# A change to a kernel

A Trainium2 kernel in raw Bass. Each change is traced through the code before it is run; then its result is given, and at the end why.

## The inputs

From the reference program:

~~~python
D_MODEL = 1024
BATCH = 1
SEQ = 512
DEPTH = 2
DEC_BATCH = 8
DEC_SEQ = 16
PAST_LEN = 512
CHUNK = 64
N_MIXERS = 2
N_A_LAYERS = (DEPTH + 1) // 2
N_B_LAYERS = DEPTH // 2
A_HEADS = 16
A_HEAD_DIM = D_MODEL // A_HEADS
A_WIDTH = A_HEADS * A_HEAD_DIM
A_PAST_CHUNKS = 8
A_PAST = A_PAST_CHUNKS * CHUNK
A_BAND = A_PAST + CHUNK
REL_CLIP = 128
B_HEADS = 16
B_KV_HEADS = 4
B_HEAD_DIM = D_MODEL // B_HEADS
B_GROUP = B_HEADS // B_KV_HEADS
IDX_HEADS = 8
IDX_DIM = 64
TOPK_MAX = 256
B_QBLOCK = 64
B_Q = B_HEADS * B_HEAD_DIM
B_KV = B_KV_HEADS * B_HEAD_DIM
B_QI = IDX_HEADS * IDX_DIM
B_SPLITS = [B_Q, B_Q + B_KV, B_Q + 2 * B_KV, B_Q + 2 * B_KV + B_QI, B_Q + 2 * B_KV + B_QI + IDX_DIM]
B_IN = B_Q + 2 * B_KV + B_QI + IDX_DIM + IDX_HEADS
D_FF = 2816
ALPHA = (2.0 * DEPTH) ** 0.25
BETA = (8.0 * DEPTH) ** -0.25
LN_EPS = 1e-5
kernel_name = 'hybrid_streaming_encoder_step'
_drawn_inputs = setup_inputs
def setup_inputs(seed: int = 0) -> dict:
    key = jax.random.key(seed)
    ks = jax.random.split(key, 20)
    f32 = jnp.float32
    n_a_cache = min(A_PAST, PAST_LEN)
    def nrm(k, shape, scale):
        return jax.random.normal(k, shape, f32) * scale
    a_w_in = nrm(ks[8], (N_A_LAYERS, D_MODEL, 3 * A_WIDTH), D_MODEL ** -0.5)
    a_w_in = a_w_in.at[..., 2 * A_WIDTH:].multiply(BETA)
    b_w_in = nrm(ks[11], (N_B_LAYERS, D_MODEL, B_IN), D_MODEL ** -0.5)
    b_w_in = b_w_in.at[..., B_Q + B_KV:B_Q + 2 * B_KV].multiply(BETA)
    return {
        'x_prompt': nrm(ks[0], (BATCH, SEQ, D_MODEL), 1.0),
        'x_sample': nrm(ks[1], (DEC_BATCH, DEC_SEQ, D_MODEL), 1.0),
        'cache_a_k': nrm(ks[2], (N_A_LAYERS, DEC_BATCH, n_a_cache, A_HEADS, A_HEAD_DIM), 1.0),
        'cache_a_v': nrm(ks[3], (N_A_LAYERS, DEC_BATCH, n_a_cache, A_HEADS, A_HEAD_DIM), BETA),
        'cache_b_k': nrm(ks[4], (N_B_LAYERS, DEC_BATCH, PAST_LEN, B_KV_HEADS, B_HEAD_DIM), 1.0),
        'cache_b_v': nrm(ks[5], (N_B_LAYERS, DEC_BATCH, PAST_LEN, B_KV_HEADS, B_HEAD_DIM), BETA),
        'cache_b_idx': nrm(ks[6], (N_B_LAYERS, DEC_BATCH, PAST_LEN, IDX_DIM), 1.0),
        'ln_g': 1.0 + nrm(ks[7], (DEPTH, 3, D_MODEL), 0.02),
        'ln_b': nrm(ks[13], (DEPTH, 3, D_MODEL), 0.02),
        'ffn_w_gate': nrm(ks[14], (DEPTH, 2, D_MODEL, D_FF), D_MODEL ** -0.5),
        'ffn_w_up': nrm(ks[15], (DEPTH, 2, D_MODEL, D_FF), D_MODEL ** -0.5),
        'ffn_w_down': nrm(ks[16], (DEPTH, 2, D_FF, D_MODEL), BETA * D_FF ** -0.5),
        'a_w_in': a_w_in,
        'a_rel_bias': nrm(ks[9], (N_A_LAYERS, A_HEADS, 2 * REL_CLIP + 1), 0.5),
        'a_w_out': nrm(ks[10], (N_A_LAYERS, A_WIDTH, D_MODEL), BETA * A_WIDTH ** -0.5),
        'b_w_in': b_w_in,
        'b_w_out': nrm(ks[12], (N_B_LAYERS, B_Q, D_MODEL), BETA * B_Q ** -0.5),
    }
def setup_inputs(seed=0):
    import zlib
    import numpy as np
    out = dict(_drawn_inputs(seed))
    spreads = {}
    factors = {'cache_a_k': 3.735, 'cache_a_v': 2.944, 'a_rel_bias': 4.789}
    for name, (base, spread) in spreads.items():
        noise = np.random.default_rng([zlib.crc32(name.encode()), seed]).standard_normal(out[name].shape)
        drawn = base * np.exp(spread * noise) if base else spread * noise
        out[name] = __import__('jax').numpy.asarray(drawn.astype(out[name].dtype))
    for name, factor in factors.items():
        out[name] = (out[name] * factor).astype(out[name].dtype)
    return out
~~~

## The kernel

This version passes the check below. Parts that the changes do not touch are left out, as marked.

~~~python
from contextlib import ExitStack
import concourse.bass as bass
from concourse import mybir
from concourse.alu_op_type import AluOpType as ALU
ACT = mybir.ActivationFunctionType
F32 = mybir.dt.float32
F32R = mybir.dt.float32r
ds = bass.ds
P = 128
BIG = 1e30
TAKEN = -3e38
def row(t, i):
# ... lines 13 to 15 left out
def hybrid_encoder_step(nc, io):
    SEQ, D = io["x_prompt"].shape[1:]
    NB, NT = io["x_sample"].shape[:2]
    F = io["ffn_w_gate"].shape[3]
    PAST = io["cache_a_k"].shape[2]
    H, DH = io["cache_a_k"].shape[3:]
    KV = io["cache_b_k"].shape[3]
    IH = io["b_w_in"].shape[2] - D - 2 * KV * DH
    IH = (IH - DH) // (DH + 1)
    CLIP = (io["a_rel_bias"].shape[2] - 1) // 2
    KD = D // P
    QT = SEQ // P
    TT = QT + NB * NT // P
    T = TT * P
    TH = T // 2
# ... lines 31 to 46 left out
    NORM_OF = [0, 2, 3, 5]
# ... lines 48 to 53 left out
    SETS = DP // 2 + 1
    KH = KD // 2
    RING = 7
    FIRST = (0, 5, 3, 1, 2, 4, 6)
    X_OF = (0, 3, 4, 2, 5, 1, 6)
# ... lines 59 to 63 left out
    NSUM = KD - 2
# ... lines 65 to 67 left out
    def op_pair(kind, dp, j):
        if dp == 0:
            return 2 * FIRST.index(j) + kind
        at = ((0, RING + KD), (2 * RING + KD, 3 * RING + KD))[(dp - 1) % 2][kind]
        return 2 * RING + CYCLE * ((dp - 1) // 2) + at + j
    def op_down(g, d):
        return 2 * RING + CYCLE * g + (RING if g < SETS - 1 else 0) + d
    def load_pair(kind, dp):
        if dp == 0:
            return kind
        at = ((0, 1 + KH), (2 + KH, 3 + KH))[(dp - 1) % 2][kind]
        return 2 + (4 + KH) * ((dp - 1) // 2) + at
# ... lines 80 to 97 left out
    with ExitStack() as ctx:
        def sb(name, shape, dt=F32, c=ctx):
            return c.enter_context(nc.sbuf_tensor(name, shape, dt))
        def sem(name):
            return ctx.enter_context(nc.semaphore(name))
        def sems(name):
            return [sem(f"{name}{s}") for s in range(2)]
        xres = sb("xres", [P, KD, T])
        raw2 = sb("raw2", [P, 2, KD * 2 * P])
        wh4 = sb("wh4", [P, 4, KH * P], F32R)
        wl4 = sb("wl4", [P, 4, KH * P], F32R)
        raw = [raw2[:, s, 0:KD * P].rearrange("p (k c) -> p k c", c=P) for s in range(2)]
        wh, wl = ([w[:, 2 * s:2 * s + 2, :].rearrange("p a (k c) -> p (a k) c", c=P) for s in range(2)] for w in (wh4, wl4))
        ident = sb("ident", [P, P])
        one = sb("one", [P, P])
        eps = sb("eps", [P, 1])
        g_t = sb("g_t", [P, 6 * KD])
        b_t = sb("b_t", [P, 6 * KD])
        nat = sb("nat", [P, 2, T])
        big = sb("big", [P, 8, T])
        mx = sb("mx", [P, 2])
# ... lines 119 to 126 stand in the diff
        prob = [big[:, 2, :], big[:, 3, :]]
        prob_t = sq
        v_new = [big[:, 5, :], big[:, 4, :]]
        xnat = big[:, :, :].rearrange("p a n -> p (a n)").rearrange("p (j d) -> p j d", d=D)
        def quarters(i):
            return big[:, i:i + 2, :].rearrange("p a (c n) -> p (a c) n", c=2)
        c_buf = [quarters(2), quarters(0)]
        sil, hf = quarters(4), quarters(6)
        front = big[:, 0:4, :].rearrange("p a n -> p (a n)")
        back = big[:, 6:8, :].rearrange("p a n -> p (a n)")
        spare = nat[:, :, :].rearrange("p a n -> p (a n)")
        at_mx, at_sum, at_inv = (sb(n, [P, 4, 2]) for n in ("at_mx", "at_sum", "at_inv"))
        same_t = sb("same_t", [P, P])
        rep = sb("rep", [8, P])
        nslope = sb("nslope", [P, H])
        nslope_s = sb("nslope_s", [P, 2])
        nsl8 = sb("nsl8", [8, 2])
        frame = sb("frame", [P, 1])
        top8 = sb("top8", [P, 4, 8])
        R0 = 88064
        def layout(name, first, second, fill=True, third=()):
            with ExitStack() as c:
                got = [sb(n, s, d, c) for n, s, d in first]
                used = 0
                for n, s, d in first:
# ... lines 152 to 156 left out
                if not fill:
                    return got + [sb(n, s, d, c) for n, s, d in third]
                if used < R0:
                    sb(f"{name}_pad", [P, (R0 - used) // 4], F32, c)
                return got + [sb(n, s, d, c) for n, s, d in second]
# ... lines 162 to 169 left out
        xh, xl = layout("std", [("std_gap", [P, R0 // 4], F32)], [("xh", [P, KD, T], F32R), ("xl", [P, KD, T], F32R)])[1:]
        (a_qT, a_kT, a_v, a_kc_t, a_toep, a_bias_s, a_qb, a_kc, a_vc, a_pt) = layout(
            "a", [("a_qT", [P, KD, T], F32), ("a_kT", [P, KD, T], F32), ("a_v", [P, TT, D], F32),
                  ("a_kc_t", [P, 2, 4, NK], F32), ("a_toep", [P, 2, SEQ], F32),
                  ("a_bias_s", [P, 2, NK], F32), ("a_qb", [P, 2, P], F32)],
            [("a_kc", [P, 2, KT_, D // 2], F32), ("a_vc", [P, 2, KT_, D // 2], F32), ("a_pt", [P, 4, SEQ], F32)])
        (b_qT, b_kT, b_v, qiT, kiT, w_nat, dist, seen, b_mask_s, work, ki_c, ki_ct, lw, qib,
         b_kdup, b_kc_t, b_qb, b_kc, b_vc, b_pt) = layout(
            "b", [("b_qT", [P, KD, T], F32), ("b_kT", [P, 2, T], F32), ("b_v", [P, TT, KV * DH], F32),
                  ("qiT", [P, 4, T], F32), ("kiT", [P, T], F32), ("w_nat", [P, TT, IH], F32),
# ... lines 180 to 184 left out
        ps = ctx.enter_context(nc.psum_tensor("ps", [P, 8, 512], F32))
# ... lines 186 to 190 left out
        w_lo = sems("w_lo")
        mm_done = sems("mm_done")
        out_taken = sems("out_taken")
        f_raw = sems("f_raw")
        f_hi, f_lo, f_s, f_mm = (sem(n) for n in ("f_hi", "f_lo", "f_s", "f_mm"))
        f_snap, f_c11, f_c12, f_c22, f_c21 = (sem(n) for n in ("f_snap", "f_c11", "f_c12", "f_c22", "f_c21"))
        silu_done, h_done, h_hi, h_lo = (sem(n) for n in ("silu_done", "h_done", "h_hi", "h_lo"))
        f_dn, f_c12a = sem("f_dn"), sem("f_c12a")
        t_done, th_ready, tl_ready = (sem(n) for n in ("t_done", "th_ready", "tl_ready"))
        x_in = sems("x_in")
        ln_in = sem("ln_in")
        s_const = sem("s_const")
        zsum_done = sem("zsum_done")
# ... lines 204 to 210 stand in the diff
        rstd_done = sem("rstd_done")
        centred = sem("centred")
        scaled = sem("scaled")
        x_ready = sem("x_ready")
        xh_ready = sem("xh_ready")
        xl_ready = sem("xl_ready")
        s_ln = sem("s_ln")
        y_turned = sem("y_turned")
        y_copied = sem("y_copied")
        x_turned = sem("x_turned")
        nat_stored = sems("nat_stored")
        v_stored = sem("v_stored")
        nat_turned = sems("nat_turned")
# ... lines 224 to 322 left out
        def x_res(k):
            return xres[:, k, 0:TH] if k < KH else two(xres[:, k, :])
# ... lines 325 to 340 left out
        spread_ps = [flat[:, 2048:2048 + T], flat[:, 3072:3072 + T]]
# ... lines 342 to 368 left out
        def pipelined(e, lags, body, peel=0):
# ... lines 370 to 373 left out
            first = max((max(lags) + 1) // 2 * 2, peel)
            for t in range(first):
                step(t, t % 2, lambda d: t // 2 + d, lambda lag: t >= lag)
            with e.Fori(first // 2, NB) as b:
# ... lines 378 to 383 left out
        def _(sp):
            sp.dma_start(lnraw[:, 0, :], io["ln_g"].rearrange("l j (k p) -> (l j k) p", p=P)).then_inc(ln_in, 16)
            sp.dma_start(lnraw[:, 1, :], io["ln_b"].rearrange("l j (k p) -> (l j k) p", p=P)).then_inc(ln_in, 16)
            for half in range(2):
                c = slice(D // 2 * half, D // 2 * (half + 1))
                sp.dma_start(xnat[:, 0:TT - 1, c], io["x_prompt"].rearrange("o (j p) d -> p (o j) d", p=P)[:, :, c]).then_inc(x_in[half], 16)
                sp.dma_start(xnat[:, TT - 1, c], io["x_sample"].rearrange("b t d -> (b t) d")[:, c]).then_inc(x_in[half], 16)
# ... lines 391 to 402 left out
            def store_rows(i):
                r = STEP * i
                sp.dma_start(bass.AP(tensor=skewed.tensor, offset=r * (L_EXT + P + 1),
                                     ap=[[P * (L_EXT + P), H], [L_EXT + P + 1, STEP], [1, L_EXT]]),
                             tab[0:H, :].unsqueeze(1).to_broadcast([H, STEP, L_EXT])).then_inc(tab_stored, 16)
            def ffn(f, skip=0):
# ... lines 409 to 425 left out
                def down_step(g, d):
                    load = load_down(g, d)
                    first, tiles = set_tiles(g)
                    if d % 2 == 0:
                        space(load)
                        sp.dma_start(raw2[:, load % 2, 0:tiles * 2 * P].rearrange("p (k c) -> p k c", c=2 * P),
                                     wd[:, first:first + tiles, P * d:P * (d + 2)]).then_inc(f_raw[load % 2], 16)
# ... lines 433 to 448 left out
            def cached(m):
# ... lines 450 to 453 left out
                def unit(b, s, k):
                    waits = not isinstance(b, int) or b > 0
                    if k == 0:
                        if waits:
                            for bank in {kx_bank(m, s, p) for p in range(mix["pairs"])}:
                                p, ago = (2 + bank, 4) if m == 0 else (0, 1)
                                sp.wait_ge(kx_done[bank], kx_index(m, b, s, p) + (1 - ago))
# ... lines 461 to 475 left out
                def first():
# ... lines 477 to 481 left out
                return first, others
# ... lines 483 to 507 left out
            first, others = cached(0)
# ... lines 509 to 517 left out
            first()
# ... lines 519 to 525 left out
            q0, k0, v0, i0 = 0, D, D + KV * DH, D + 2 * KV * DH
# ... lines 527 to 559 left out
            first, others = cached(1)
            first()
# ... lines 562 to 565 left out
            for k in range(KD):
                sp.wait_ge(y_copied, k + 1)
                c = slice(P * k, P * (k + 1))
                store_tile(k % 2, P, io["y_prompt"][0, :, c].rearrange("(j p) c -> p j c", p=P),
                           io["y_sample"][:, :, c].rearrange("b t c -> (b t) c"))
            for s in range(2):
                sp.wait_ge(nat_stored[s], 32 * ([6, 5][s] + KD // 2))
        @block.gpsimd
        def _(pool):
            for s in range(2):
                pool.sem_inc(w_lo[s], 1)
            for s in (pnorm_done, pnorm_done):
                pool.sem_inc(s, 1)
# ... lines 579 to 585 stand in the diff
                pool.wait_ge(w_hi[s], n + 1)
                nc.gpsimd.tensor_tensor(wl[s][:, 0:kt, :], raw[s][:, 0:kt, :], wh[s][:, 0:kt, :].bitcast(F32),
                                        ALU.subtract).then_inc(w_lo[s], 1)
            def steps(base, count, kt, kt_next):
                if count > 1:
                    with pool.Fori(0, count - 1) as i:
                        for s in range(2):
                            split_low(s, i + (base + 1), kt)
                if kt_next:
                    for s in range(2):
                        split_low(s, base + count, kt_next)
            def x_low(base):
                for k in range(KD - 2):
                    pool.wait_ge(xh_ready, base + k + 1)
                    pool.wait_ge(x_ready, base + k + 1)
                    nc.gpsimd.tensor_tensor(xl[:, k, :], xres[:, k, :], xh[:, k, :].bitcast(F32),
                                            ALU.subtract).then_inc(xl_ready, 1)
            def x_low_blocks(base):
                for k in range(KD):
                    pool.wait_ge(xh_ready, base + k + 1)
                    pool.wait_ge(x_ready, base + k + 1)
                    nc.gpsimd.tensor_tensor(x_block(xbl, k), x_res(k), x_block(xbh, k).bitcast(F32),
                                            ALU.subtract).then_inc(xl_ready, 1)
# ... lines 609 to 632 left out
            def scale_probs(m, u):
# ... lines 634 to 636 left out
                for r in range(2):
                    pr = prob_buf(m, u, r)[:, 0:w]
                    nc.gpsimd.tensor_scalar(pr, pr, at_inv[:, u % 4, r:r + 1], 1.0, ALU.mult, ALU.mult).then_inc(at_normed, 1)
            def slope_bias(u):
# ... lines 641 to 644 left out
                for r in range(2):
                    h = 2 * t + r
                    nc.gpsimd.tensor_scalar(bias_buf(u, r)[:, 0:w], seen[:, off:off + w], nslope[:, h:h + 1], 1.0,
                                            ALU.mult, ALU.mult).then_inc(bias_ready, 1)
            def normalise(m):
                for u in range(UNITS_S):
# ... lines 651 to 655 left out
                    nc.gpsimd.tensor_scalar(pr, pr, rinv[:, u % 2:u % 2 + 1], 1.0, ALU.mult, ALU.mult).then_inc(pnorm_done, 1)
            def mask_bias(u, cg):
                pool.wait_ge(mask_loaded[u % 2], 16 * (u // 2 + 1))
                pool.wait_ge(score_done, cg + 1)
                nc.gpsimd.tensor_scalar(nat[:, u % 2, 0:NK], b_mask_s[:, u % 2, :], nslope_s[:, u % 2:u % 2 + 1], 1.0,
                                        ALU.mult, ALU.mult).then_inc(bias_ready, 1)
# ... lines 662 to 701 left out
                if u + 2 < NU:
                    slope_bias(u + 2)
            normalise(1)
            steps(b_out, B_OUT, KD, None)
            x_low_blocks(5 * KD)
        @block.scalar
        def _(act):
            def split_high(s, n, kt):
                act.wait_ge(raw_loaded[s], n * 16 + 16)
                act.wait_ge(mm_done[s], n + 1)
                nc.scalar.activation(wh[s][:, 0:kt, :], raw[s][:, 0:kt, :], ACT.Copy).then_inc(w_hi[s], 1)
            def square_of(n, d, norm):
                act.wait_ge(out_taken[d % 2], n + 2)
# ... lines 715 to 720 stand in the diff
                        d = 2 * i + s
                        if i < DOWN - 1:
                            split_high(s, base + i + 1, KD)
                        elif s == 0:
                            high(f, 0)
                        else:
                            for q in range(1, 5):
                                high(f, q)
                        square_of(base + i, d, norm)
                for q in range(5, RING):
                    high(f, q)
            def high(f, q):
                a, x, j = operand[q]
# ... lines 734 to 754 left out
            def ffn(f, finish):
# ... lines 756 to 788 left out
                def late_h(q):
                    a, dp, j = operand[q]
                    if a == 1 and j == 6:
                        high_h(f, dp)
                def down_step(g, d):
                    q = op_down(g, d)
                    act.wait_ge(f_mm, OPS * f + q + 1)
                    if q + RING < OPS:
                        high(f, q + RING)
                    if g == SETS - 1:
                        L = NORM_OF[f]
                        act.wait_ge(f_dn, KD * (SETS * f + g) + d + 1)
                        act.wait_ge(h_lo, DP * (f + 1))
# ... lines 802 to 807 stand in the diff
                def finish(d):
                    if d >= KD - 2:
                        s = d - (KD - 2)
                        act.wait_ge(f_mm, OPS * f + OPS - 1 + s)
                        split_high(s, n, KD)
                return finish
            def to_ffn(f):
                def finish(d):
                    for q in {3: (0,), 4: (1,), 5: (2,), 6: (3, 4), 7: (5, 6)}.get(d, ()):
# ... lines 817 to 826 stand in the diff
                    if split:
                        src = sq[:, k % 2, 0:TH] if k < KH else two(sq[:, k % 2, :])
                        nc.scalar.activation(x_block(xbh, k), src, ACT.Identity, scale=g, bias=b).then_inc(xh_ready, 1)
                    elif not last:
                        nc.scalar.activation(xh[:, k, :], sq[:, k % 2, :], ACT.Identity, scale=g, bias=b).then_inc(xh_ready, 1)
                    nc.scalar.activation(xres[:, k, :], sq[:, k % 2, :], ACT.Identity, scale=g, bias=b).then_inc(x_ready, 1)
                    if last and k >= 1:
                        y_out(k - 1)
                if last:
                    y_out(KD - 1)
            def y_out(k):
                act.wait_ge(y_turned, k + 1)
                act.wait_ge(nat_stored[k % 2], 32 * ([6, 5][k % 2] + k // 2))
# ... lines 840 to 854 left out
            def exps(cg, s, w):
# ... lines 856 to 858 left out
                nc.scalar.activation(prob[s][:, 0:w], score[s][:, 0:w], ACT.Exp, bias=mx[:, s:s + 1], scale=-1.0,
                                     accum_out=rsum[:, s:s + 1]).then_inc(exp_done, 1)
            def prompt(m):
                for u in range(NU + 4):
                    if u < NU:
                        U, w = m * NU + u, P * (u % QT + 1)
                        for r in range(2):
# ... lines 866 to 869 left out
                            nc.scalar.activation(pr, pr, ACT.Exp, bias=at_mx[:, u % 4, r:r + 1], scale=-1.0,
# ... lines 871 to 916 left out
            for k in range(KD):
# ... lines 918 to 923 left out
                nc.scalar.activation(xres[:, k, :], src, ACT.Copy).then_inc(x_ready, 1)
# ... lines 925 to 978 left out
        def _(dve):
            def slopes():
                dve.wait_ge(const_b, 19 + H)
                for s in range(2):
                    if s:
                        dve.wait_ge(slope_mm, 1)
                    nc.vector.tensor_tensor_reduce(out=top8[0:8, s, :], in0=ident[0:8, 0:8], in1=nslope[0:8, 8 * s:8 * s + 8],
                                                   scale=1.0, scalar=0.0, op0=ALU.mult, op1=ALU.add,
                                                   accum_out=nsl8[:, s:s + 1]).then_inc(slope_mm, 1)
                dve.wait_ge(slope_mm, 3)
                nc.vector.tensor_copy(nslope_s[:], ps[:, 5, 0:2]).then_inc(s_const, 1)
            def add_stats(L, d, taken, count):
                if d < KD - 1:
                    dve.wait_ge(taken, count)
                    if d:
                        if d > 1:
                            dve.wait_ge(zsum_done, NSUM * L + d - 1)
                        nc.vector.tensor_tensor(zsum, xres[:, 0, :] if d == 1 else zsum, xres[:, d, :],
                                                ALU.add).then_inc(zsum_done, 1)
                        dve.wait_ge(sq_done, L * KD + d + 1)
                        if d > 1:
                            dve.wait_ge(qsum_done, NSUM * L + d - 1)
                        nc.vector.tensor_tensor(qsum, sq[:, 0, :] if d == 1 else qsum, sq[:, d % 2, :],
                                                ALU.add).then_inc(qsum_done, 1)
            def down(base, norm, f):
                for i in range(DOWN):
                    for s in range(2):
                        d, z = 2 * i + s, xres[:, 2 * i + s, :]
                        if i == DOWN - 1:
                            sums(f, s, 0)
# ... lines 1009 to 1012 left out
                        nc.vector.scalar_tensor_tensor(out=two(z), in0=two(z), scalar=ALPHA, in1=out2(s),
                                                       op0=ALU.mult, op1=ALU.add).then_inc(out_taken[s], 1)
                        add_stats(norm, d, out_taken[s], base + i + 2)
            def sums(f, kind, dp):
                load = load_pair(kind, dp)
                n = 4 * (2 * DP * f + pair_no(kind, dp))
                a11, a21, a12, a22 = (quarter_of(load, h, c) for h, c in ((0, 0), (0, 1), (1, 0), (1, 1)))
                s1, s2, s3, s4 = (sum_of(kind, dp, i) for i in range(4))
                dve.wait_ge(f_raw[load % 2], raw_count(f, load))
                if f or dp:
                    dve.wait_ge(f_lo, OPS * f + op_pair(kind, dp, 0) - 2)
                nc.vector.tensor_tensor(s1, a21, a22, ALU.add).then_inc(f_s, 1)
                nc.vector.tensor_tensor(s3, a11, a21, ALU.subtract).then_inc(f_s, 1)
                dve.wait_ge(f_s, n + 1)
                nc.vector.tensor_tensor(s2, s1, a11, ALU.subtract).then_inc(f_s, 1)
                dve.wait_ge(f_s, n + 3)
                nc.vector.tensor_tensor(s4, a12, s2, ALU.subtract).then_inc(f_s, 1)
            def low(f, q):
                dve.wait_ge(f_hi, OPS * f + q + 1)
                k = tiles_of(q)
                nc.vector.tensor_tensor(low_of(q)[:, 0:k, :], weights_of(q), high_of(q)[:, 0:k, :].bitcast(F32),
                                        ALU.subtract).then_inc(f_lo, 1)
            def diff(f, base, i):
                lo, hi = xres[:, 0:KH, :], xres[:, KH:KD, :]
# ... lines 1037 to 1041 left out
                nc.vector.tensor_tensor(tt[:, i, :, :], x, y, ALU.subtract).then_inc(t_done, 1)
            def low_diff(f, i):
                dve.wait_ge(th_ready, 4 * f + i + 1)
                nc.vector.tensor_tensor(xbl[:, 3 + i, :, :], tt[:, i, :, :], xbh[:, 3 + i, :, :].bitcast(F32),
                                        ALU.subtract).then_inc(tl_ready, 1)
            def ffn(f, base):
                def pair_step(kind, dp, j):
# ... lines 1049 to 1063 left out
                    if j == 6 and kind:
# ... lines 1065 to 1071 left out
                        nc.vector.scalar_tensor_tensor(out=hf, in0=sil, scalar=0.5, in1=c, op0=ALU.mult,
                                                       op1=ALU.mult).then_inc(h_done, 1)
# ... lines 1074 to 1082 left out
                def next_operand(q):
                    if q + RING < OPS:
                        a, x, j = operand[q + RING]
                        if a < 2 and x and j == 0:
                            sums(f, a, x)
                        low(f, q + RING)
                def low_h(dp):
                    dve.wait_ge(h_hi, DP * f + dp + 1)
                    nc.vector.tensor_tensor(h_tiles(hl, dp), hf, h_tiles(hh, dp).bitcast(F32), ALU.subtract).then_inc(h_lo, 1)
# ... lines 1092 to 1095 left out
                def down_step(g, d):
                    q = op_down(g, d)
                    z, L, n = xres[:, d, :], NORM_OF[f], KD * (SETS * f + g) + d
                    b = down_bank(d)
                    dve.wait_ge(f_mm, OPS * f + q + 1)
                    nc.vector.scalar_tensor_tensor(out=two(z), in0=two(z), scalar=ALPHA if g == 0 else 1.0,
                                                   in1=ps[:, b:b + 2, 0:TH], op0=ALU.mult, op1=ALU.add).then_inc(f_dn, 1)
                    next_operand(q)
                    if g == SETS - 1:
                        add_stats(L, d, f_dn, n + 1)
                        if f == 1 and d in (1, 2):
                            sums(f + 1, d - 1, 0)
                        if f == 1:
                            for q in {4: (0,), 5: (1, 2), 6: (3, 4)}.get(d, ()):
                                low(f + 1, q)
                diff(f, base, 0)
                ffn_order(pair_step, down_step)
            def norm(L, last=False, split=None):
                def centre(k):
                    nc.vector.tensor_tensor(xres[:, k, :], xres[:, k, :], spread_ps[0], ALU.subtract).then_inc(centred, 1)
# ... lines 1116 to 1130 stand in the diff
                    dve.wait_ge(centred, L * KD + k + 1)
                    if k >= 2:
                        dve.wait_ge(x_ready, (L + 1) * KD + k - 1)
                    nc.vector.tensor_tensor(sq[:, k % 2, :], xres[:, k, :], spread_ps[1], ALU.mult).then_inc(scaled, 1)
                if last or split:
                    return
                base = (L + 1) * KD
                dve.wait_ge(xl_ready, base + KD - 2)
                for k in range(KD - 2, KD):
                    dve.wait_ge(xh_ready, base + k + 1)
                    dve.wait_ge(x_ready, base + k + 1)
                    nc.vector.tensor_tensor(xl[:, k, :], xres[:, k, :], xh[:, k, :].bitcast(F32), ALU.subtract).then_inc(xl_ready, 1)
            def keys(m, n, i, t, stores):
# ... lines 1144 to 1154 left out
            def bias_scores(cg, s, w, scores, bias, out=None):
# ... lines 1156 to 1158 left out
                nc.vector.tensor_tensor_reduce(out=(score[s] if out is None else out)[:, 0:w], in0=scores, in1=bias,
                                               scale=-1.0, scalar=3e38, op0=ALU.add, op1=ALU.min, accum_out=mx[:, s:s + 1]).then_inc(score_done, 1)
            def bias_pair(m, u):
                U, t, qt = m * NU + u, u // QT, u % QT
                w = P * (qt + 1)
                for r in range(2):
                    if m == 0:
                        if qt == 0:
                            dve.wait_ge(bias_ready, 2 * t + r + 1)
                        bias = toep_buf(t, r)[:, SEQ - w:SEQ]
                    else:
                        dve.wait_ge(bias_ready, H + 2 * u + r + 1)
                        bias = bias_buf(u, r)[:, 0:w]
# ... lines 1172 to 1174 left out
                    nc.vector.tensor_tensor_reduce(out=prob_buf(m, u, r)[:, 0:w], in0=ps[:, 2 * (u % 2) + r, 0:w], in1=bias,
                                                   scale=-1.0, scalar=3e38, op0=ALU.add, op1=ALU.min,
                                                   accum_out=at_mx[:, u % 4, r:r + 1]).then_inc(at_biased, 1)
            def invert_sums(m, u):
# ... lines 1179 to 1182 left out
                nc.vector.reciprocal(at_inv[:, u % 4, :], at_sum[:, u % 4, :]).then_inc(at_inverted, 1)
# ... lines 1184 to 1192 left out
            def attention(m):
# ... lines 1194 to 1208 left out
                def unit(b, s, k):
# ... lines 1210 to 1230 left out
                    elif k == 2:
# ... lines 1232 to 1236 left out
                        nc.vector.reciprocal(rinv[:, s:s + 1], rsum[:, s:s + 1]).then_inc(rinv_done, 1)
# ... lines 1238 to 1252 left out
                for k in range(KD):
                    nc.vector.tensor_copy(xh[:, k, :], mix["qT"][:, k, :]).then_inc(oh_ready, 1)
                    dve.wait_ge(oh_ready, m * KD + k + 1)
                    nc.vector.tensor_tensor(xl[:, k, :], mix["qT"][:, k, :], xh[:, k, :].bitcast(F32),
                                            ALU.subtract).then_inc(ol_ready, 1)
            def selection():
                dve.wait_ge(dist_done, 4)
                nc.vector.scalar_tensor_tensor(out=dist[:], in0=dist[:], scalar=-1.0, in1=dist[:], op0=ALU.mult,
                                               op1=ALU.max).then_inc(cut_done, 1)
                nc.vector.tensor_tensor_reduce(out=qib_scratch, in0=same_t[:, 0:NT], in1=b_mask_s[:, 1, 0:NT], scale=1.0,
                                               scalar=0.0, op0=ALU.mult, op1=ALU.add, accum_out=frame[:]).then_inc(cut_done, 1)
# ... lines 1264 to 1267 left out
                nc.vector.scalar_tensor_tensor(out=b_mask_s[:, 0, :], in0=b_mask_s[:, 0, :], scalar=-1.0,
                                               in1=b_mask_s[:, 0, :], op0=ALU.mult, op1=ALU.max).then_inc(cut_done, 1)
# ... lines 1270 to 1280 left out
                nc.vector.tensor_tensor(lw[:].rearrange("p (b x) -> p b x", x=P + NT)[:, :, 0:NT],
                                        ps[:, 2, 0:P].rearrange("p (b x) -> p b x", x=NT),
                                        same_t[:].rearrange("p (b x) -> p b x", x=NT), ALU.mult).then_inc(lw_ready, 1)
# ... lines 1284 to 1293 left out
                for i in range(3 * IH):
# ... lines 1295 to 1300 left out
                    if h == 0:
                        nc.vector.tensor_scalar(wk, score[i % 2][:, 0:w], w_nat[:, q, 0:1], None, ALU.mult).then_inc(ix_acc, 1)
                    else:
                        dve.wait_ge(ix_acc, i)
                        nc.vector.scalar_tensor_tensor(out=wk, in0=score[i % 2][:, 0:w], scalar=w_nat[:, q, h:h + 1],
                                                       in1=wk, op0=ALU.mult, op1=ALU.add).then_inc(ix_acc, 1)
# ... lines 1307 to 1336 left out
                for x in range(4):
                    nc.vector.tensor_scalar(outs[x], tiles[x], TAKEN / 2, BIG, ALU.is_gt, ALU.mult).then_inc(seen_done, 1)
# ... lines 1339 to 1348 left out
            sums(0, 0, 0)
            sums(0, 1, 0)
# ... lines 1351 to 1355 left out
            nc.vector.tensor_copy(tab[0:H, 0:NK - CLIP], rb[:, 0:1].to_broadcast([H, NK - CLIP])).then_inc(tab_built, 1)
            dve.wait_ge(s_ln, 1)
            nc.vector.tensor_copy(g_t[:], ps[:, 4, 0:6 * KD]).then_inc(s_const, 1)
            nc.vector.tensor_copy(b_t[:], ps[:, 4, 64:64 + 6 * KD]).then_inc(s_const, 1)
# ... lines 1360 to 1376 left out
            for s in range(2):
                dve.wait_ge(w_hi[s], b_out + 1)
                nc.vector.tensor_tensor(wl[s][:, 0:KD, :], raw[s][:, 0:KD, :], wh[s][:, 0:KD, :].bitcast(F32),
                                        ALU.subtract).then_inc(w_lo[s], 1)
# ... lines 1381 to 1389 left out
        def _(pe):
            def unit(s, n, kt, xa, xb):
                pe.wait_ge(w_lo[s], n + 2)
                pe.wait_ge(out_taken[s], n + 1)
                for k in range(kt):
                    for j, (w, x) in enumerate(((wh[s], xa), (wh[s], xb), (wl[s], xa))):
                        for c in range(2):
                            mm = nc.tensor.matmul(ps[:, 2 * s + c, 0:TH], w[:, k, :], x[:, k, TH * c:TH * (c + 1)],
                                                  start=k == 0 and j == 0, stop=k == kt - 1 and j == 2)
                mm.then_inc(mm_done[s], 1)
            def first_pair(n, high, low, base):
                def products(s, parts, k, last=False):
                    for w, x in parts:
                        for c in range(2):
                            mm = nc.tensor.matmul(ps[:, 2 * s + c, 0:TH], w[:, k, :], x[:, k, TH * c:TH * (c + 1)],
                                                  start=k == 0 and w is wh[s] and x is xh, stop=last and x is xl)
                    if last:
                        mm.then_inc(mm_done[s], 1)
# ... lines 1408 to 1419 left out
            def pairs(base, first, count, kt, xa, xb):
                if count > first:
                    with pe.Fori(first, count) as i:
                        for s in range(2):
                            unit(s, i + base, kt, xa, xb)
            def ffn(f, base):
                def pair_step(kind, dp, j):
                    q, no = op_pair(kind, dp, j), 2 * DP * f + pair_no(kind, dp)
                    bank, x = 3 * kind + (0, 1, 0, 1, 0, 2, 0)[j], X_OF[j]
                    if dp == 0 and j == 3:
                        bank = 6 + kind
# ... lines 1431 to 1445 left out
                    if dp == 0 and j in (0, 5):
                        k0 = base + (KH if j == 5 else 0)
                        for k in range(KH):
                            pe.wait_ge(xh_ready, k0 + k + 1)
                            for w in (wh_, wl_):
                                nc.tensor.matmul(ps[:, bank, 0:TH], w[:, k, :], xbh[:, x, k, :], start=k == 0 and w is wh_,
                                                 stop=False)
                        for k in range(KH):
                            pe.wait_ge(xl_ready, k0 + k + 1)
                            mm = nc.tensor.matmul(ps[:, bank, 0:TH], wh_[:, k, :], xbl[:, x, k, :], start=False,
                                                  stop=k == KH - 1)
                    else:
                        for k in range(KH):
                            for i, (w, xb) in enumerate(((wh_, xbh), (wh_, xbl), (wl_, xbh))):
                                mm = nc.tensor.matmul(ps[:, bank, 0:TH], w[:, k, :], xb[:, x, k, :],
                                                      start=starts and k == 0 and i == 0, stop=k == KH - 1 and i == 2,
                                                      skip_group_check=not starts)
                    mm.then_inc(f_mm, 1)
                def down_products(g, d, first, last, tiles):
                    q, b = op_down(g, d), down_bank(d)
                    wh_, wl_ = high_of(q), low_of(q)
                    for k in range(first, last):
                        for i, (w, x) in enumerate(((wh_, hh), (wh_, hl), (wl_, hh))):
                            for c in range(2):
                                mm = nc.tensor.matmul(ps[:, b + c, 0:TH], w[:, k, :], x[:, k, TH * c:TH * (c + 1)],
                                                      start=k == 0 and i == 0, stop=k == tiles - 1 and i == 2)
                    return mm
# ... lines 1473 to 1490 left out
                        if d == 1:
                            pe.wait_ge(h_lo, DP * (f + 1))
                            for e in range(2):
                                down_products(g, e, 2, tiles, tiles).then_inc(f_mm, 1)
                        return
                    down_waits(g, d)
                    if d == 0:
                        pe.wait_ge(h_lo, DP * f + 2 * g + 1)
                    down_products(g, d, 0, tiles, tiles).then_inc(f_mm, 1)
                ffn_order(pair_step, down_step)
            def statistics(L, taken, count):
                def sums(i, of, first):
# ... lines 1503 to 1516 stand in the diff
                    pe.wait_ge(nat_taken[s], t + 1)
                    if before and s:
                        before()
                    r = rows[s]
                    for j in range(TT):
                        o = 2048 + 1024 * s + P * j
                        mm = nc.tensor.transpose(flat[:, o:o + r], stage[s][0:r, P * j:P * (j + 1)], ident[0:r, 0:r])
                    mm.then_inc(nat_turned[s], 1)
            def attention(m):
                mix = MIX[m]
                def scores(u):
                    U, t, qt = m * NU + u, u // QT, u % QT
# ... lines 1529 to 1535 left out
                def turn_probs(u):
                    U, qt = m * NU + u, u % QT
                    for r in range(2):
# ... lines 1539 to 1541 left out
                        for k in range(qt + 1):
                            mm = nc.tensor.transpose(ps[:, 4 + r, P * k:P * (k + 1)],
                                                     prob_buf(m, u, r)[:, P * k:P * (k + 1)], ident[:])
                        mm.then_inc(at_turned, 1)
                def outputs(u):
# ... lines 1547 to 1551 left out
                    for k in range(qt + 1):
                        for r in range(2):
                            col = DH * (2 * t + r) if m == 0 else DH * (t // 2)
                            mm = nc.tensor.matmul(ps[DH * r:DH * (r + 1), 6 + t % 2, P * qt:P * (qt + 1)],
                                                  mix["v"][:, k, col:col + DH], mix["pt"][:, 2 * (u % 2) + r, P * k:P * (k + 1)],
                                                  start=k == 0, stop=k == qt)
                    mm.then_inc(at_summed, 1)
# ... lines 1559 to 1572 left out
                M = P // n_pairs
                def stream(b, s, k):
                    cg = b * 2 + (m * UNITS + s)
                    if k == 0:
                        pe.wait_ge(k_loaded[s], b * 16 + 16 * (m * NB + 1))
                        for p in range(n_pairs):
                            bank = kx_bank(m, s, p)
                            pe.wait_ge(kx_taken[bank], kx_index(m, b, s, p) + 1)
                            for q in range(KT_):
                                mm = nc.tensor.transpose(ps[:, 6 + bank, P * q:P * (q + 1)],
                                                         mix["kc"][:, s, q, P * p:P * (p + 1)], ident[:])
                            mm.then_inc(kx_done[bank], 1)
                    elif k == 1:
                        pe.wait_ge(o_copied, b * 2 + (m * UNITS_S + s + 1))
                        nc.tensor.transpose(ps[:, 4 + s, P:2 * P], o_nat(m, s), ident[:]).then_inc(o_turned, 1)
                    elif k == 2:
                        for bank in {kx_bank(m, s, p) for p in range(n_pairs)}:
                            p = n_pairs - 2 + bank if m == 0 else 0
                            pe.wait_ge(kx_taken[bank], kx_index(m, b, s, p) + 2)
                        pe.wait_ge(qb_ready, b * 2 + (m * UNITS_S + s + 1))
                        pe.wait_ge(score_done, cg + 2)
                        for lo, hi in ((0, PAST), (PAST, NK)):
                            for p in range(n_pairs):
                                mm = nc.tensor.matmul(flat[M * p:M * (p + 1), lo:hi], mix["qb"][:, s, M * p:M * (p + 1)],
                                                      mix["kc_t"][:, s, p, lo:hi], start=True, stop=True)
                        mm.then_inc(s_done, 1)
                    elif k == 3:
# ... lines 1600 to 1602 left out
                        for q in range(KT_):
                            nc.tensor.transpose(ps[:, 2 + s, P * q:P * (q + 1)], prob[s][:, P * q:P * (q + 1)], ident[:])
                        nc.tensor.transpose(ps[0:NT, 4 + s, 256:256 + P], prob[s][:, PAST:NK], ident[:]).then_inc(prob_turned, 1)
                    else:
# ... lines 1607 to 1614 left out
                        for p in range(n_pairs):
                            mm = nc.tensor.matmul(ps[M * p:M * (p + 1), 4 + s, 0:P],
                                                  prob_t[0:NT, s, PAST + M * p:PAST + M * (p + 1)],
                                                  v_new[s][0:NT, P * p:P * (p + 1)], start=False, stop=True)
                        mm.then_inc(o_done, 1)
# ... lines 1620 to 1623 left out
            def indexer():
# ... lines 1625 to 1631 left out
                def sum_heads(b):
                    pe.wait_ge(is_relu, b + 1)
                    for lo, hi in ((0, PAST), (PAST, NK)):
                        mm = nc.tensor.matmul(flat[:, 3072 + lo:3072 + hi], lw[:, P * b:P * (b + 1)],
                                              relu_s[b % 2][:, lo:hi], start=b == 0, stop=b == NB - 1)
                    mm.then_inc(ws_mm, 1)
# ... lines 1638 to 1642 left out
                for b in range(NB):
                    pe.wait_ge(ki_loaded[b % 2], 16 * (b // 2 + 1))
                    for q in range(KT_):
                        mm = nc.tensor.transpose(ps[0:DH, b % 2, P * q:P * (q + 1)], ki_c[:, b % 2, q, :], ident[:])
                    mm.then_inc(ki_turned, 1)
                    for i in range(each * b, each * (b + 1)):
                        prompt(i)
                    pe.wait_ge(ki_ready, b + 1)
                    pe.wait_ge(qib_ready, b + 1)
                    if b >= 1:
                        pe.wait_ge(is_relu, b)
                    nc.tensor.matmul(dots_s[:, 0:PAST], qib[:, b % 2, :], ki_ct[:, b % 2, :], start=True, stop=True)
                    nc.tensor.matmul(dots_s[:, PAST:NK], qib[:, b % 2, :],
                                     kiT[0:DH, SEQ + NT * b:SEQ + NT * (b + 1)], start=True, stop=True).then_inc(is_mm, 1)
                    if b >= 1:
                        sum_heads(b - 1)
                sum_heads(NB - 1)
# ... lines 1660 to 1666 stand in the diff
                if k % (KD // 2) == 0:
                    pe.wait_ge(x_in[k // (KD // 2)], 32)
                if k >= 2:
                    pe.wait_ge(x_ready, k - 1)
                for j in range(TT):
                    o = 1024 * (k % 2) + P * j
                    mm = nc.tensor.transpose(flat[:, o:o + P], xnat[:, j, P * k:P * (k + 1)], ident[:])
                mm.then_inc(x_turned, 1)
            pe.wait_ge(x_ready, KD)
            ffn(0, 0)
            statistics(0, f_dn, KD * SETS)
            first_pair(a_in, xh_ready, xl_ready, KD)
# ... lines 1679 to 1685 stand in the diff
                turn(i + (a_in + A_Q), i)
            attention(0)
            project_out(a_out, 0)
            statistics(1, out_taken[1], a_out + DOWN + 1)
            ffn(1, 2 * KD)
            statistics(2, f_dn, 2 * KD * SETS)
            ffn(2, 3 * KD)
            statistics(3, f_dn, 3 * KD * SETS)
            first_pair(b_in, xh_ready, xl_ready, 4 * KD)
            for i in (1, 2):
                for s in range(2):
                    unit(s, b_in + i, KD, xh, xl)
            turn(b_in + 2, A_K + A_V, (DH, IH), weights_by_row)
# ... lines 1699 to 1709 left out
            for k in range(KD):
# ... lines 1711 to 1713 left out
                for j in range(TT):
                    o = 1024 * (k % 2) + P * j
                    mm = nc.tensor.transpose(flat[:, o:o + P], xres[:, k, P * j:P * (j + 1)], ident[:])
                mm.then_inc(y_turned, 1)
# ... lines 1718 to 1722 left out
def kernel(**inputs):
# ... lines 1724 to 1729 left out
    for name, a in inputs.items():
# ... lines 1731 to 1734 left out
        io[name] = nc.dram_tensor(f"in_{name}", a.shape, _mybir.dt.from_np(a.dtype), kind="ExternalInput").ap()
    for name, shape in _OUTS:
        io[name] = nc.dram_tensor(f"out_{name}", shape, _mybir.dt.float32, kind="ExternalOutput").ap()
# ... lines 1738 to 1740 left out
~~~

## The check

Each version is built for the chip and then run in the instruction-level simulator with its race detector on. The run must end, and the outputs must be finite and agree with the reference within bounds. A version can fail by a data race, a semaphore race, a deadlock, NaN or inf, wrong values, a read of memory that it has not written, or a refusal by the build. The simulator fills memory that was never written with NaN and refuses most reads of bytes that still belong to an earlier tile. The race detector takes semaphore waits and drains, with what follows from them, as order. Queue order serves between TensorE's matmuls and transposes, except in the row-tile case below; on another engine it does not order a compute instruction's write after an earlier compute instruction's read, whatever the distance. It also counts as data races, when nothing orders them, two engines on one PSUM bank and 32-partition quadrant, reads included; two matmuls from different row tiles of one tiling mode into one bank and quadrant; and two Pool instructions in which different Q7 cores both read or both write the same 16 partitions, the cores being counted from each operand's start partition. A wait on an engine's compute instruction covers its earlier compute instructions. Most reads of SBUF or PSUM bytes last written under another tensor's name are refused, padding included.

## Change 1, to the kernel above

~~~diff
--- before.py
+++ after.py
@@ -119,8 +119,8 @@
         rsum = sb("rsum", [P, 2])
         rinv = sb("rinv", [P, 2])
         zsum, qsum = big[:, 0, :], big[:, 1, :]
-        m2, var = big[:, 2, :], big[:, 3, :]
-        std = m2
+        mean_c, m2, var, std, rstd = (sb(n, [P, TT]) for n in ("mean_c", "m2", "var", "std", "rstd"))
+        ones, ready = sb("ones", [P, 1]), sb("ready", [P, 1])
         sq = big[:, 6:8, :]
         stage = [big[:, 4, :], big[:, 5, :]]
         score = [big[:, 0, :], big[:, 1, :]]
@@ -204,7 +204,7 @@
         sq_done = sem("sq_done")
         qsum_done = sem("qsum_done")
         mean_done = sem("mean_done")
-        msq_done = sem("msq_done")
+        cols_done, mc_done, spread = sem("cols_done"), sem("mc_done"), sem("spread")
         m2_done = sem("m2_done")
         var_done = sem("var_done")
         std_done = sem("std_done")
@@ -579,7 +579,8 @@
             nc.gpsimd.memset(ident[:], 0.0).then_inc(s_const, 1)
             nc.gpsimd.memset(eps[:], EPS).then_inc(s_const, 1)
             nc.gpsimd.memset(one[:], 1.0 / D).then_inc(s_const, 1)
-            pool.wait_ge(s_const, 3)
+            nc.gpsimd.memset(ones[:], 1.0 / D).then_inc(s_const, 1)
+            pool.wait_ge(s_const, 4)
             nc.gpsimd.affine_select(out=ident[:], in_=ident[:], compare_op=ALU.not_equal, fill=1.0, base=0,
                                     pattern=[[-1, P]], channel_multiplier=1).then_inc(s_const, 1)
             def split_low(s, n, kt):
@@ -715,6 +716,10 @@
                 if d >= 2:
                     act.wait_ge(qsum_done, NSUM * norm + max(d - 2, 1))
                 nc.scalar.activation(sq[:, d % 2, :], xres[:, d, :], ACT.Square).then_inc(sq_done, 1)
+                if d == KD - 2:
+                    load_root()
+            def load_root():
+                nc.scalar.activation(ready[:], eps[:], ACT.Sqrt)
             def down(base, norm, f):
                 for i in range(DOWN):
                     for s in range(2):
@@ -802,6 +807,8 @@
                         if d >= 2:
                             act.wait_ge(qsum_done, NSUM * L + max(d - 2, 1))
                         nc.scalar.activation(sq[:, d % 2, :], xres[:, d, :], ACT.Square).then_inc(sq_done, 1)
+                        if d == KD - 2:
+                            load_root()
                         finish(d)
                 ffn_order(pair_step, down_step)
             def to_project(f, n):
@@ -817,10 +824,8 @@
                         high(f, q)
                 return finish
             def norm(L, last=False, split=False):
-                act.wait_ge(mean_done, L + 1)
-                nc.scalar.activation(m2, spread_ps[0], ACT.Square).then_inc(m2_done, 1)
                 act.wait_ge(var_done, L + 1)
-                nc.scalar.activation(std, var, ACT.Sqrt, bias=eps[:, 0:1]).then_inc(std_done, 1)
+                nc.scalar.activation(std[:], var[:], ACT.Sqrt, bias=eps[:, 0:1]).then_inc(std_done, 1)
                 for k in range(KD):
                     act.wait_ge(scaled, L * KD + k + 1)
                     g, b = (t[:, L * KD + k:L * KD + k + 1] for t in (g_t, b_t))
@@ -1116,15 +1121,19 @@
                 if split:
                     low(split, 5)
                     low(split, 6)
+                dve.wait_ge(cols_done, 2 * L + 1)
+                nc.vector.tensor_copy(mean_c[:], ps[:, 7, 0:TT]).then_inc(mc_done, 1)
+                dve.wait_ge(mc_done, L + 1)
+                nc.vector.tensor_tensor(m2[:], mean_c[:], mean_c[:], ALU.mult).then_inc(m2_done, 1)
                 dve.wait_ge(m2_done, L + 1)
-                centre(0)
-                dve.wait_ge(msq_done, L + 1)
-                nc.vector.tensor_tensor(var, spread_ps[1], m2, ALU.subtract).then_inc(var_done, 1)
-                for k in range(1, 3):
+                dve.wait_ge(cols_done, 2 * L + 2)
+                nc.vector.tensor_tensor(var[:], ps[:, 7, 8:8 + TT], m2[:], ALU.subtract).then_inc(var_done, 1)
+                dve.wait_ge(std_done, L + 1)
+                nc.vector.reciprocal(rstd[:], std[:]).then_inc(rstd_done, 1)
+                dve.wait_ge(mean_done, L + 1)
+                for k in range(3):
                     centre(k)
-                dve.wait_ge(std_done, L + 1)
-                nc.vector.reciprocal(spread_ps[1], std).then_inc(rstd_done, 1)
-                dve.wait_ge(rstd_done, L + 1)
+                dve.wait_ge(spread, L + 1)
                 for k in range(KD):
                     if k + 3 < KD:
                         centre(k + 3)
@@ -1503,14 +1512,27 @@
                     for lo, hi in ((0, 512), (512, T)):
                         mm = nc.tensor.matmul(spread_ps[i][:, lo:hi], one[:], of[:, lo:hi], start=first, stop=not first)
                     return mm
+                def columns(at, of, first):
+                    for j in range(TT):
+                        mm = nc.tensor.matmul(ps[:, 7, at + j:at + j + 1], of[:, P * j:P * (j + 1)], ones[:, 0:1],
+                                              start=first and at == 0 and j == 0, stop=not first and at == 8 and j == TT - 1,
+                                              skip_group_check=True)
+                    return mm
                 pe.wait_ge(zsum_done, NSUM * (L + 1))
+                columns(0, zsum, True)
+                pe.wait_ge(qsum_done, NSUM * (L + 1))
+                columns(8, qsum, True)
+                pe.wait_ge(taken, count)
+                columns(0, xres[:, KD - 1, :], False).then_inc(cols_done, 1)
+                pe.wait_ge(sq_done, KD * (L + 1))
+                columns(8, sq[:, 1, :], False).then_inc(cols_done, 1)
                 sums(0, zsum, True)
-                pe.wait_ge(qsum_done, NSUM * (L + 1))
-                sums(1, qsum, True)
-                pe.wait_ge(taken, count)
                 sums(0, xres[:, KD - 1, :], False).then_inc(mean_done, 1)
-                pe.wait_ge(sq_done, KD * (L + 1))
-                sums(1, sq[:, 1, :], False).then_inc(msq_done, 1)
+                pe.wait_ge(rstd_done, L + 1)
+                for j in range(TT):
+                    mm = nc.tensor.matmul(spread_ps[1][:, P * j:P * (j + 1)], rstd[:, j:j + 1].to_broadcast([P, P]), ident[:],
+                                          start=True, stop=True)
+                mm.then_inc(spread, 1)
             def turn(n, t, rows=(P, P), before=None):
                 for s in range(2):
                     pe.wait_ge(out_taken[s], n + 2)
@@ -1660,7 +1682,7 @@
             def weights_by_row():
                 nc.tensor.matmul(ps[:, 2, 0:P], rep[:], stage[1][0:IH, SEQ:T], start=True, stop=True).then_inc(lw_mm, 1)
             pe.wait_ge(ln_in, 32)
-            pe.wait_ge(s_const, 4)
+            pe.wait_ge(s_const, 5)
             nc.tensor.transpose(ps[:, 4, 0:6 * KD], lnraw[:, 0, :], ident[0:6 * KD, 0:6 * KD])
             nc.tensor.transpose(ps[:, 4, 64:64 + 6 * KD], lnraw[:, 1, :], ident[0:6 * KD, 0:6 * KD]).then_inc(s_ln, 1)
             for k in range(KD):
@@ -1679,7 +1701,7 @@
             pairs(a_in, 1, A_Q, KD, xh, xl)
             pe.wait_ge(slope_mm, 2)
             nc.tensor.matmul(ps[:, 5, 0:2], rep[:], nsl8[:], start=True, stop=True).then_inc(slope_mm, 1)
-            pe.wait_ge(s_const, 7)
+            pe.wait_ge(s_const, 8)
             with pe.Fori(0, A_K + A_V) as i:
                 for s in range(2):
                     unit(s, i + (a_in + A_Q), KD, xh, xl)
~~~

### Trace

1. The diff, hunk by hunk.
 - Tiles: `mean_c, m2, var, std, rstd` become SBUF [P, 5], and `ones`, `ready` become [P, 1]. `m2`/`var` leave `big[2]`, `big[3]`.
 - Semaphores: `msq_done` goes; `cols_done, mc_done, spread` come.
 - Pool: one more memset (`ones`), and its wait goes from 3 to 4.
 - Scalar: `load_root()` runs after the Square of d == KD-2, in both projection and FFN paths.
 - Scalar norm: the Square of the mean is dropped, and Sqrt works on [P, 5].
 - Vector norm: copy, square, subtract and reciprocal on [P, 5], then centre(0..2), then `wait_ge(spread)`.
 - PE statistics: `columns` into bank 7 at 0:5 and 8:13, `sums` only for the mean, then a broadcast of rstd into `spread_ps[1]`.
 - PE waits on `s_const`: 4 to 5 and 7 to 8.

2. Sizes: KD = 8, SEQ = 512, NB*NT = 128, so T = 640 and TT = 5. NSUM = 6. `spread_ps[0]` is flat 2048:2688, banks 4 and 5. `spread_ps[1]` is flat 3072:3712, bank 6 and columns 0:128 of bank 7.

3. Space, in bytes per partition.
 - xres 20480, raw2 16384, wh4 + wl4 16384, ident + one 1024, eps 4, g_t + b_t 384, nat 5120, big 20480, mx/rsum/rinv 24, at_* 96, same_t + rep 1024, and nslope to top8 212. These make 81616.
 - The overlays take 88064 + 40960 = 129024, for a total of 210640.
 - The new tiles add 5*20 + 8 = 108, giving 210748. Even at 32 bytes a tile the growth is 224.
 - The Trainium skill's SBUF page puts the usable size near 208 KiB = 212992. The printed tensors fit. Further tensors could stand in omitted lines, but the growth is slight.

4. Constant counts. Pool gives 4 memsets + 1 affine_select = 5. Vector adds `g_t` and `b_t` (7) and `nslope_s` (8). PE waits 5 before using `ident`, and 8 before reusing bank 5. The fourth memset writes `ones` before PE reads it, since the affine_select follows the wait for 4. The counts agree.

5. `load_root`: it reads `eps`, written by a Pool memset. At L = 0 it follows `f_mm` waits in the down step, and PE had waited for `s_const` 5 before any of those matmuls, so `eps` is complete. `ready` is read by nobody. Successive writes of it are a norm apart on Scalar, with that norm's waits between them: the Sqrt after the first `load_root` raises `std_done`, Vector waits for it, and Scalar later waits for `scaled`. Closed.

6. Values. `columns(at, of, ...)` uses `of[:, P*j:P*(j+1)]` as stationary and `ones[:, 0:1]` as moving. The output is of.T times 1/D, one token per partition, for j = 0..4. The spread matmul has stationary `rstd[:, j:j+1].to_broadcast([P, P])` and moving `ident`, so out[m, n] = rstd[n, j]. That is 1/std for token P*j+n on every partition, as `scaled` needs. Var is E[x²] - mean². Both operands are fp32 in SBUF and the output is in PSUM. `var` takes one PSUM input and one SBUF input, which is legal.

7. Accumulation bits in bank 7. Start is set only for `columns(0, zsum, True)` at j = 0, which clears the bank's bits in all four quadrants. Columns 1..4 and 8..12 then find clear bits and overwrite. The two False calls find set bits and add. This is the idiom in the Trainium skill's PSUM page: first_mm only on the first matmul in that bank, with disjoint columns. Stop comes at `at == 8 and j == TT - 1`. Closed for values.

8. Is bank 7 free when `columns(0, zsum, True)` begins? That needs `zsum_done` 6*(L+1), i.e. the add for d = 6, which waited for `f_dn` or `out_taken` of d = 6. The Vector queue had earlier passed the wait for `sq_done` of d = 5, so earlier Scalar work is covered. Could d = 7 still be using bank 7? `down_bank` is left out. In the projection path the outputs are at `2 * s + c`, banks 0..3. In the FFN path the earlier code wrote banks 6 and 7 after `qsum_done` of d = 6, which does not depend on d = 7. No fault follows from the printed lines.

9. Bank 7 between PE and Vector. PE issues, in order:
 - `columns(0, xres[:, KD - 1, :], False).then_inc(cols_done, 1)`, raising cols_done to 2L+1;
 - `pe.wait_ge(sq_done, KD * (L + 1))`;
 - `columns(8, sq[:, 1, :], False).then_inc(cols_done, 1)`, raising it to 2L+2.

 Vector issues `dve.wait_ge(cols_done, 2 * L + 1)` and then `tensor_copy(mean_c[:], ps[:, 7, 0:TT])`. For L = 0 the copy is released at 1. PE's next five matmuls write ps[:, 7, 8:13]. Both touch bank 7 on all 128 partitions. Does anything order them?

10. Search for an edge in either direction.
 - Copy before the matmuls: PE would need a wait on `mc_done` or a later Vector semaphore. It waits only for `sq_done` = 8, raised by Scalar's Square of d = 7. That Square waits for d = 7 of the residual (`f_dn` or `out_taken`) and an earlier `qsum_done`. None of these follow the copy.
 - Matmuls before the copy: Vector would need cols_done 2L+2, which it waits for only later, before `var`.
 - With `split`, `low(split, 5)` and `low(split, 6)` come first and wait for `f_hi`. That is Scalar work issued in `finish(7)`, after the Square of d = 7. It shows that PE has been released, not that its matmuls have finished. It even brings the two accesses closer in time.

11. Disjoint columns do not help. The Trainium skill's PSUM page says a TensorE write and a VectorE read of one bank × quadrant collide whatever the address, with an error and mostly wrong data for the reader. The check counts it too. In the old code the early Vector and Scalar reads were of `spread_ps[0]`, banks 4 and 5, while PE wrote banks 6 and 7. The new placement of both column groups in bank 7 removed that separation. The suspicion stands.

12. Remaining places.
 - `var` waits for 2L+2, so all bank 7 columns are complete. PE's next matmuls are `sums(0, ...)` into banks 4 and 5. Clean.
 - The spread matmul j = 4 overwrites bank 7 0:128 after `rstd_done`, which follows `var`. Clean.
 - The centre calls read banks 4 and 5 after `mean_done`, while PE writes banks 6 and 7. Clean.
 - `rstd` is rewritten one norm later, after the Vector wait on `spread`. `std` and `var` are separated by `var_done` and `std_done`. `m2` is waited for through `m2_done`.
 - `sq[:, 0, :]` is rewritten by `scaled` after `spread`, which covers PE's reads of `sq`.
 - No cycle: PE's wait for `rstd_done` depends on `cols_done` and Scalar's Sqrt, both raised before it.

13. Weighing. Values, counts, space and progress hold on the printed lines. The unordered pair in bank 7, the `mean_c` copy against `columns(8, sq[:, 1, :], False)`, is present in every norm, first at L = 0. It is missing an edge on every schedule, so a detector working from waits should report it. The forecast is a data race of the PSUM bank kind.

Verdict before the run: it fails with a data race (chance of passing: 4 in 100).

### Result

The version failed with a data race.

~~~text
PsumBankConflict: PSUM bank conflict (core 0): DVE READ(ps) and the earlier PE WRITE(ps) both use PSUM bank 7, partitions 0-31, and nothing orders them: the earlier instruction is PE instruction #2966 and engine DVE is only synchronized with PE instructions through #2961.
Prior Instruction I-17564 :  PE Matmult out=[dt.float32@ps_set+3596:[[4096, 128], [1, 1]]] in=[dt.float32@ones_set:[[1, 128], [1, 1]], dt.float32@big_set+4992:[[5120, 128], [1, 128]]] start_tensor_calc=False stop_tensor_calc=True tile_size=(128, 128) tile_position=(0, 0)  update:S[cols_done]++1
Current Instruction I-8560 : DVE TensorCopy wait:S[cols_done]>=1 out=[dt.float32@mean_c_set:[[5, 128], [1, 5]]] in=[dt.float32@ps_set+3584:[[4096, 128], [1, 5]]]  update:S[mc_done]++1
~~~

## Trying a fix

Steps 9 to 11 found this. PE #2961 ends the first `cols_done` group; #2966 is the write of column 12 (3596 - 3584), unordered before DVE's `mean_c` copy. The copy must wait for `2 * L + 2`, the count `var` already needs.

~~~diff
--- before.py
+++ after.py
@@ -1122,5 +1122,5 @@
                     low(split, 5)
                     low(split, 6)
-                dve.wait_ge(cols_done, 2 * L + 1)
+                dve.wait_ge(cols_done, 2 * L + 2)
                 nc.vector.tensor_copy(mean_c[:], ps[:, 7, 0:TT]).then_inc(mc_done, 1)
                 dve.wait_ge(mc_done, L + 1)
~~~

At `2 * L + 2` all matmuls of both column groups are complete, and PE next writes bank 7 only after `rstd_done`, which follows the copy and `var`. The last `columns` call needs no result of this norm, so no cycle arises; space and counts are unchanged. What remains is a fault hidden until now: the broadcast stationary operand, the bank 7 accumulation bits, or rounding in the new variance path. These look sound on the printed lines. Chance of passing: 86 in 100.

The patched version passed the check.

The pass confirms that the wait for `2 * L + 2` orders the copy after all column sums, and the check found no second fault; the patched version was not run on a chip. It cures the fault. It gives up the overlap of the copy and the square of the mean with the last five second-moment matmuls. The later wait for the same count is now redundant. A wait on `mc_done` in PE before those matmuls would be another place to mend.

## Why change 1 failed

The deciding rule is that two engines on one PSUM bank and 32-partition quadrant must be ordered, whatever the columns. It comes from the Trainium skill's PSUM page and the check. Before the change, the early reads were of banks 4 and 5, and bank 6 and 7 results were read only after `msq_done`. A chip would be exposed too if the accesses overlap, which was not tried.

The trace in hindsight. Steps 9 to 11 decided it: the early release, the search for an edge in both directions, and the shared bank despite disjoint columns. Step 3 rested partly on omitted tiles and step 8 on the left-out `down_bank`. The failing run reached DVE's copy, so the build did not refuse for space. The patched version keeps the same new tiles and still starts its bank 7 columns after `zsum_done`, so in the simulator both doubts close. Step 10 places the Scalar work behind `low(split, 5)` and `low(split, 6)` in `finish(7)`. That holds after an FFN; after a projection it is the `for q in range(5, RING)` loop in Scalar's `down`, also after the last Square, so the conclusion stands. The trace named no second fault, and none appeared.

To carry over. When a change packs several small PSUM results into one bank and lets another engine read the first at an intermediate semaphore value, check that the producer's next matmuls go to a different bank or 32-partition quadrant or wait for that read, or that the reader waits for the last of them; disjoint columns do not separate them.
